# A change to a kernel

A Trainium2 kernel in Tile. Each change is traced through the code before it is run; then its result is given, and at the end why.

## The inputs

From the reference program:

~~~python
D_MODEL = 1024
BATCH = 1
SEQ = 512
DEPTH = 2
HEAD_DIM = 64
GRID_W = 64
ROPE_THETA = 10000.0
NORM_EPS = 1e-6
NEG_INF = -1e30
A_Q_HEADS = 8
A_KV_HEADS = 2
A_RADIUS = 128
B_PAIRS = ((128, 1), (512, 4), (2048, 16))
B_HEADS_PER_GROUP = 2
B_HEADS = B_HEADS_PER_GROUP * len(B_PAIRS)
C_HEADS = 4
C_QK_DIM = 32
C_V_DIM = 2 * C_QK_DIM
C_Q_BLOCK = 128
D_HEADS = 4
NA_ROWS = 8
NA_COLS = 16
D_MLP = 4 * D_MODEL
N_BRANCHES = 4
A_Q_COLS = A_Q_HEADS * HEAD_DIM
A_KV_COLS = A_KV_HEADS * HEAD_DIM
B_COLS = B_HEADS * HEAD_DIM
C_QK_COLS = C_HEADS * 2 * C_QK_DIM
C_V_COLS = C_HEADS * C_V_DIM
D_COLS = D_HEADS * HEAD_DIM
GATE_COLS = N_BRANCHES * D_MODEL
IN_SPLITS = (A_Q_COLS, A_KV_COLS, A_KV_COLS, B_COLS, B_COLS, B_COLS,
             C_QK_COLS, C_QK_COLS, C_V_COLS, D_COLS, D_COLS, D_COLS, GATE_COLS)
IN_COLS = sum(IN_SPLITS)
A_OUT = A_Q_HEADS * HEAD_DIM
B_OUT = B_HEADS_PER_GROUP * HEAD_DIM
C_OUT = C_HEADS * C_V_DIM
D_OUT = D_HEADS * HEAD_DIM
def setup_inputs(seed: int = 0) -> dict:
    key = jax.random.key(seed)
    ks = jax.random.split(key, 19)
    f32 = jnp.float32
    nrm = lambda kk, shape, sc: jax.random.normal(kk, shape, f32) * sc
    gain = lambda kk, shape: 1.0 + 0.02 * jax.random.normal(kk, shape, f32)
    return {
        "x": nrm(ks[0], (BATCH, SEQ, D_MODEL), 1.0),
        "attn_norm_g": gain(ks[1], (DEPTH, D_MODEL)),
        "w_in": nrm(ks[2], (DEPTH, D_MODEL, IN_COLS), D_MODEL ** -0.5),
        "a_qk_norm_g": gain(ks[3], (DEPTH, 2, HEAD_DIM)),
        "a_sink": nrm(ks[4], (DEPTH, A_Q_HEADS), 0.5),
        "b_qk_norm_g": gain(ks[5], (DEPTH, 2, HEAD_DIM)),
        "c_qk_norm_g": gain(ks[6], (DEPTH, 2, C_QK_DIM)),
        "c_lambda": nrm(ks[7], (DEPTH, 4, C_QK_DIM), 0.1),
        "c_subln_g": gain(ks[8], (DEPTH, C_V_DIM)),
        "d_qk_norm_g": gain(ks[9], (DEPTH, 2, HEAD_DIM)),
        "d_rel_bias": nrm(ks[10], (DEPTH, D_HEADS, 2 * NA_ROWS - 1, 2 * NA_COLS - 1), 0.1),
        "w_branch_a": nrm(ks[11], (DEPTH, A_OUT, D_MODEL), A_OUT ** -0.5),
        "w_branch_b": nrm(ks[12], (DEPTH, B_OUT, D_MODEL), B_OUT ** -0.5),
        "w_branch_c": nrm(ks[13], (DEPTH, C_OUT, D_MODEL), C_OUT ** -0.5),
        "w_branch_d": nrm(ks[14], (DEPTH, D_OUT, D_MODEL), D_OUT ** -0.5),
        "w_out": nrm(ks[15], (DEPTH, D_MODEL, D_MODEL), D_MODEL ** -0.5),
        "mlp_norm_g": gain(ks[16], (DEPTH, D_MODEL)),
        "w_up": nrm(ks[17], (DEPTH, D_MODEL, D_MLP), D_MODEL ** -0.5),
        "w_down": nrm(ks[18], (DEPTH, D_MLP, D_MODEL), D_MLP ** -0.5),
    }
def setup_inputs(seed=0):
    import zlib
    import numpy as np
    out = dict(_drawn_inputs(seed))
    spreads = {}
    factors = {'attn_norm_g': 2.954,
     'a_qk_norm_g': 8.0,
     'a_sink': 8.0,
     'b_qk_norm_g': 8.0,
     'c_qk_norm_g': 4.511,
     'c_subln_g': 5.106,
     'd_qk_norm_g': 8.0,
     'd_rel_bias': 6.527}
    for name, (base, spread) in spreads.items():
        noise = np.random.default_rng([zlib.crc32(name.encode()), seed]).standard_normal(out[name].shape)
        drawn = base * np.exp(spread * noise) if base else spread * noise
        out[name] = __import__('jax').numpy.asarray(drawn.astype(out[name].dtype))
    for name, factor in factors.items():
        out[name] = (out[name] * factor).astype(out[name].dtype)
    return out
~~~

## The kernel

This version passes the check below. Parts that the changes do not touch are left out, as marked.

~~~python
import math
from contextlib import ExitStack
import numpy as np
import concourse.bass as bass
import concourse.tile as tile
from concourse import mybir
from concourse.masks import make_identity
F32 = mybir.dt.float32
F32R = mybir.dt.float32r
I32 = mybir.dt.int32
AF = mybir.ActivationFunctionType
ALU = mybir.AluOpType
AX = mybir.AxisListType
PSUM = bass.MemoryType.PSUM
DRAM = bass.MemoryType.DRAM
P = 128
S = 512
NT = S // P
D = 1024
KD = D // P
DEPTH = 2
MLP = 4096
EPS = 1e-6
BIG = 1e30
TOP = 3.0e38
RSQRT_MAGIC = float(0x5F3759DF)
A_Q, A_K, A_V = 0, 512, 640
B_Q, B_K, B_V = 768, 1152, 1536
C_Q, C_K, C_V = 1920, 2176, 2432
D_Q, D_K, D_V = 2688, 2944, 3200
GATES = 3456
class Weights:
    def __init__(self):
        self.units = []
        self.size = 0
    def add(self, layer, name, k0, kk, segs):
        n = sum(w for _, w in segs)
        off = self.size
        self.units.append((off, layer, name, k0, kk, tuple(segs), n))
        self.size += P * kk * n
        return off, n
    def pack(self, mats):
        flat = np.empty(self.size, np.float32)
        for off, layer, name, k0, kk, segs, n in self.units:
            rows = mats[name][layer][k0 * P:(k0 + kk) * P].reshape(kk, P, -1)
            dst = flat[off:off + P * kk * n].reshape(P, kk, n)
            c = 0
            for s, w in segs:
                dst[:, :, c:c + w] = rows[:, :, s:s + w].transpose(1, 0, 2)
                c += w
        return flat
TOTAL_W = DEPTH * (D * 7552 + (512 + 128 + 256 + 256) * D + D * D + 2 * D * MLP)
NSTACK, NV, NPROB, NPT, NYS = 6, 3, 9, 5, 13
NQK = 4
CHAIN = 9.0
NPOOL = 5
NQS = 2
EVAC = 'act'
NLO, NHI, NRAW = 4, 4, 3
NLEFT, NRIGHT, NSPLIT = 3, 6, 2
BACKLOG = 1.0
STREAM = "D0 gD1 D1 A0 A1 gD2 zD2 gD0 zD0 zD1 B0 B1 B2 gA0 zA0 gA2 C0 zA2 gA1 zA1 C1 gB1 zB1 gC1 gB2 gB0 zB0 zB2 gC0 zC1 zC0 gC2 zC2"
class Job:
    def __init__(self, left):
        self.left = left
class Pair:
    def __init__(self, scored, done):
        self.turn, self.left, self.scored, self.done = 0, 2, scored, done
class Plan:
    def __init__(self):
        self.t = {"pe": 0.0, "dve": 0.0, "act": 0.0, "pool": 0.0}
        self.tasks = []
        self.free = {}
    def use(self, engine, us):
        self.t[engine] = max(self.t[engine], self.t["pe"]) + us
    def take(self, what, n=1):
        self.free[what] -= n
        assert self.free[what] >= 0, what
    def give(self, what, n=1):
        self.free[what] += n
    def has(self, what, n=1):
        return lambda: self.free[what] >= n
    def add(self, priority, gen):
        self.tasks.append([priority, len(self.tasks), gen, 0.0])
        self.tasks.sort(key=lambda x: (x[0], x[1]))
    def run(self):
        while self.tasks:
            best, wake = None, None
            for x in self.tasks:
                if callable(x[3]):
                    if x[3]():
                        best = x
                        break
                elif x[3] <= self.t["pe"]:
                    best = x
                    break
                else:
                    wake = x[3] if wake is None else min(wake, x[3])
            if best is None:
                assert wake is not None, "the plan cannot go on"
                self.t["pe"] = wake
                continue
            try:
                got = next(best[2])
            except StopIteration:
                self.tasks.remove(best)
                continue
            if callable(got):
                best[3] = got
            else:
                late = max(0.0, max(self.t["dve"], self.t["act"]) - self.t["pe"])
                best[3] = self.t["pe"] + BACKLOG * late + got if got else 0.0
def size(ap):
    n = 1
    for d in ap.shape[1:]:
        n *= d
    return n
def lambda_init(layer):
    return 0.8 - 0.6 * math.exp(-0.3 * layer)
class Net:
    def __init__(self, ctx, tc, ins, out, depth=DEPTH):
# ... lines 122 to 126 left out
        pool = lambda name, bufs, **kw: ctx.enter_context(tc.tile_pool(name=name, bufs=bufs, **kw))
        self.const = pool("const", 1)
        self.hp = pool("hp", 1)
        self.wp = pool("wp", 1)
        self.mm = pool("mm", 3, space=PSUM)
# ... lines 132 to 134 left out
    def setup(self):
        nc, c, I = self.nc, self.const, self.ins
        self.ident = c.tile([P, P], F32, name="ident")
        make_identity(nc, self.ident)
        self.ident_r = c.tile([P, P], F32R, name="ident_r")
        nc.vector.tensor_copy(self.ident_r, self.ident)
        self.rope64n = c.tile([P, 2, NT, 32], F32, name="rope64n")
        self.rope32n = c.tile([P, 2, NT, 16], F32, name="rope32n")
        nc.sync.dma_start(self.rope64n, I["rope64n"])
        nc.sync.dma_start(self.rope32n, I["rope32n"])
        self.blk = c.tile([P, 2], F32, name="blk")
# ... lines 146 to 148 left out
    def balanced_copy(self, out, in_):
        self.turn ^= 1
        if self.turn:
            self.nc.scalar.copy(out, in_)
        else:
            self.nc.vector.tensor_copy(out, in_)
    def act(self, n):
        self.plan.use("act", 0.06 + n / 1230)
    def dve(self, n, fast=False):
        self.plan.use("dve", 0.07 + n / (1920 if fast else 960))
    def pe(self, n):
        self.plan.t["pe"] += n / 2400
    def split(self, hi, lo, src):
        self.nc.scalar.copy(hi, src)
        self.nc.vector.tensor_tensor(lo, src, hi.bitcast(F32), op=ALU.subtract)
        self.act(size(src))
        self.dve(size(src))
    def transpose(self, out, in_):
        short = in_.dtype == F32R
        self.nc.tensor.transpose(out, in_, self.ident_r if short else self.ident)
        self.pe(128 if short else 256)
    def rsqrt(self, pool, ss, n, scale, tag, eng=None):
        nc = self.nc
        eng = eng or nc.gpsimd
        y = pool.tile([P, n], F32, name=f"rs_y_{tag}", tag=f"rs_y_{tag}")
        v = pool.tile([P, n], F32, name=f"rs_v_{tag}", tag=f"rs_v_{tag}")
        w = pool.tile([P, n], F32, name=f"rs_w_{tag}", tag=f"rs_w_{tag}")
        nc.vector.tensor_scalar(v, ss, scale, EPS, op0=ALU.mult, op1=ALU.add)
        nc.vector.tensor_scalar(y.bitcast(I32), v.bitcast(I32), -0.5, RSQRT_MAGIC, op0=ALU.mult, op1=ALU.add)
        for _ in range(3):
# ... lines 179 to 183 left out
    def unit(self, layer, name, k0, kk, segs):
        nc = self.nc
        off, n = self.W.add(layer, name, k0, kk, segs)
        raw = self.wp.tile([P, kk, n], F32, name="w_raw", tag="w_raw", bufs=NRAW)
        hi = self.wp.tile([P, kk, n], F32R, name="w_hi", tag="w_hi", bufs=NHI)
        lo = self.wp.tile([P, kk, n], F32R, name="w_lo", tag="w_lo", bufs=NLO)
# ... lines 190 to 195 left out
        return hi, lo
    def chunk(self, layer, name, k0, kt, segs, order=None):
        n = sum(w for _, w in segs)
        kk = max(1, min(kt, 768 // n))
        while kt % kk:
            kk -= 1
        got = []
        starts = range(0, kt, kk)
        if order:
            starts = sorted(starts, key=lambda k: max(order.index(k + j) for j in range(kk)))
        for k in starts:
            hi, lo = self.unit(layer, name, k0 + k, kk, segs)
            got += [(k + j, hi[:, j, :], lo[:, j, :]) for j in range(kk)]
        return got
    @staticmethod
    def col_chunks(start, total):
        c, left = start, total
        while left:
            w = 384 if left >= 384 else left
            yield c, w
            c += w
            left -= w
    def mm3(self, ps, st, mv, first, last):
        nc = self.nc
        nc.tensor.matmul(ps, st[0], mv[0], start=first, stop=False)
        nc.tensor.matmul(ps, st[0], mv[1], start=False, stop=False)
        nc.tensor.matmul(ps, st[1], mv[0], start=False, stop=last)
        self.pe(3 * size(mv[0]))
    def tm_steps(self, ps, act, toks, units):
        for i, (k, hi, lo) in enumerate(units):
            self.mm3(ps, (act[0][:, k, toks], act[1][:, k, toks]), (hi, lo), i == 0, i == len(units) - 1)
            if i % 2:
                yield 0
    def fm_steps(self, ps, act, units, c0, toks=slice(0, S)):
        for i, (k, hi, lo) in enumerate(units):
            self.mm3(ps, (hi[:, c0:c0 + P], lo[:, c0:c0 + P]), (act[0][:, k, toks], act[1][:, k, toks]),
                     i == 0, i == len(units) - 1)
            if i % 2:
                yield 0
    def tm_group(self, *args):
        for _ in self.tm_steps(*args):
            pass
    def fm_group(self, *args):
        for _ in self.fm_steps(*args):
            pass
    def squares(self, pool, x, ms):
        junk = pool.tile([P, x.shape[1]], F32, name="norm_sq", tag="norm_sq", bufs=1)
        self.nc.scalar.activation(junk, x, AF.Square, scale=D ** -0.5, accum_out=ms)
    def load_gain(self, pool, gain):
        g = pool.tile([P, D], F32, name="norm_g", tag="norm_g", bufs=1)
        self.nc.sync.dma_start(g, gain.partition_broadcast(P))
        return g
    def norm(self, pool, X, ms, g):
        nc = self.nc
        hi = self.hp.tile([P, KD, S], F32R, name="h_hi", tag="h_hi")
        lo = self.hp.tile([P, KD, S], F32R, name="h_lo", tag="h_lo")
        stt = nc.vector.scalar_tensor_tensor
        for t in range(NT):
            small = lambda name: pool.tile([P, 1], F32, name=name, tag=name, bufs=4)
            v, vh, y, w = small("norm_v"), small("norm_vh"), small("norm_y"), small("norm_w")
            nc.vector.tensor_scalar(v, ms[t][0], EPS, None, op0=ALU.add)
            for part in ms[t][1:]:
                nc.vector.tensor_tensor(v, v, part, op=ALU.add)
            nc.vector.tensor_scalar(y.bitcast(I32), v.bitcast(I32), -0.5, RSQRT_MAGIC, op0=ALU.mult, op1=ALU.add)
            nc.vector.tensor_scalar_mul(vh, v, -0.5)
            for _ in range(3):
                stt(w, y, y, vh, op0=ALU.mult, op1=ALU.mult)
                stt(y, w, 1.5, y, op0=ALU.add, op1=ALU.mult)
            for half in range(2):
                cs = slice(half * S, half * S + S)
                h = pool.tile([P, S], F32, name="norm_h", tag="norm_h", bufs=4)
                stt(h, X[t][:, cs], y, g[:, cs], op0=ALU.mult, op1=ALU.mult)
                ps = self.sps.tile([P, 4, P], F32, name="tp", tag="s")
                for j in range(4):
                    self.transpose(ps[:, j, :], h[:, j * P:(j + 1) * P])
                self.split(hi[:, half * 4:half * 4 + 4, t * P:(t + 1) * P],
                           lo[:, half * 4:half * 4 + 4, t * P:(t + 1) * P], ps)
        return hi, lo
    def load_gains(self, pool, layer):
        nc, I = self.nc, self.ins
        self.gain = {}
        for m, dh in (("a", 64), ("b", 64), ("c", 32), ("d", 64)):
            t = pool.tile([P, 2, dh], F32, name=f"gain_{m}", bufs=1)
# ... lines 279 to 281 left out
        self.sink = pool.tile([P, 8], F32, name="sink", bufs=1)
        nc.sync.dma_start(self.sink, I["a_sink"][layer].partition_broadcast(P))
        self.nsink = pool.tile([P, 8], F32, name="nsink", bufs=1)
        nc.vector.tensor_scalar_mul(self.nsink, self.sink, -1.0)
        lam = pool.tile([P, 4, 32], F32, name="lam", bufs=1)
        nc.sync.dma_start(lam.rearrange("p a d -> p (a d)"),
                          I["c_lambda"][layer].rearrange("a d -> (a d)").partition_broadcast(P))
        pr = pool.tile([P, 2, 32], F32, name="lam_pr", bufs=1)
        nc.vector.tensor_tensor(pr, lam[:, 0:4:2, :], lam[:, 1:4:2, :], op=ALU.mult)
        sm = pool.tile([P, 2], F32, name="lam_sm", bufs=1)
        nc.vector.tensor_reduce(sm, pr, axis=AX.X, op=ALU.add)
        ex = pool.tile([P, 2], F32, name="lam_ex", bufs=1)
        nc.scalar.activation(ex, sm, AF.Exp)
        self.nlam = pool.tile([P, 1], F32, name="nlam", bufs=1)
        nc.vector.tensor_tensor(self.nlam, ex[:, 1:2], ex[:, 0:1], op=ALU.subtract)
        nc.vector.tensor_scalar(self.nlam, self.nlam, -lambda_init(layer), None, op0=ALU.add)
        self.subln = pool.tile([P, 1], F32, name="subln", bufs=1)
        for half in range(2):
# ... lines 300 to 302 left out
    def rope_tables(self, pool, m, cs):
# ... lines 304 to 306 left out
        cg = pool.tile([P, NT, 2, dh], F32, name="cg", tag="cg", bufs=1)
        sg = pool.tile([P, NT, 2, dh], F32, name="sg", tag="sg", bufs=1)
# ... lines 309 to 319 left out
    def flat_gain(self, pool):
        g = self.gain["d"]
        t = pool.tile([P, 2, 64], F32, name="dgain", bufs=1)
        self.nc.vector.tensor_scalar_mul(t[:, 0, :], g[:, 0, :], -(64 ** -0.5))
        self.nc.vector.tensor_copy(t[:, 1, :], g[:, 1, :])
        return t
    def qk_norm(self, pool, ps, t, nq, nk, dh, rope=None, flat=None):
        nc = self.nc
        nh = nq + nk
        n = nh * dh
        hf = dh // 2
        qn = pool.tile([P, nh, dh], F32, name="qk_n", tag="qk_n", bufs=NQK)
        nc.scalar.copy(qn, ps[:, 0:n].rearrange("p (h d) -> p h d", d=dh))
        sq = pool.tile([P, nh, dh], F32, name="qk_sq", tag="qk_sq", bufs=2)
# ... lines 334 to 336 left out
        ss = pool.tile([P, nh], F32, name="qk_ss", tag="qk_ss", bufs=2)
# ... lines 338 to 357 left out
    def halves(self, pool, o, nq, nk, dh):
# ... lines 359 to 361 left out
        if dh == 64:
            b = pool.tile([P, nq + 2 * nk, 2 * dh], F32R, name="qk_s", tag="qk_s", bufs=NQS)
# ... lines 364 to 370 left out
        else:
            b = pool.tile([P, nq + nk, 3 * dh], F32R, name="qk_s", tag="qk_s", bufs=NQS)
# ... lines 373 to 376 left out
        for hi, one, lo, src_hi, src_lo in todo:
# ... lines 378 to 382 left out
    def project(self, pool, layer, job, order, segs, nq, nk, dh, rope=None, flat=None, plain=False, vcols=True):
        nc, plan = self.nc, self.plan
        nh = nq + nk
# ... lines 386 to 395 left out
        job.slots = count
# ... lines 397 to 401 left out
        units = self.chunk(layer, "in", 0, KD, segs)
        stacks = [pool.tile([P, 2, S], F32 if plain else F32R, name="stack", tag="stack", bufs=NSTACK) for _ in range(count)]
        at = {x: stacks[i // 2][0:rows, i % 2, :] for i, x in enumerate(blocks)}
# ... lines 405 to 413 left out
        if vcols:
            vt = pool.tile([P, NT, 4, 64], F32 if plain else F32R, name="v", tag="v", bufs=NV)
# ... lines 416 to 419 left out
        for t in range(NT):
            toks = slice(t * P, (t + 1) * P)
            tm_width = width if order != "col" else n
            ps = self.mm.tile([P, S], F32, name="mm", tag="mm")
# ... lines 424 to 436 left out
        if vcols and order == "col":
            ps = self.mm.tile([P, S], F32, name="mm", tag="mm")
# ... lines 439 to 442 left out
    def turn_heads(self, job, stacks, os, t, blocks, rows, order):
        yield CHAIN
        for s, st in enumerate(stacks):
            tp = self.sps.tile([P, 2, 2, P], os[0].dtype, name="tp", tag="s")
# ... lines 447 to 466 left out
    def evacuate(self, out, in_):
        if EVAC == "act" or EVAC == "bal" and self.plan.t["act"] <= self.plan.t["dve"]:
            self.nc.scalar.copy(out, in_)
            self.act(size(in_))
        else:
            self.nc.vector.tensor_copy(out, in_)
            self.dve(size(in_))
    def turn_values(self, pool, job, ps, vt):
        v_t = pool.tile([P, S], F32, name="v_t", tag="pt", bufs=NPT)
        self.nc.scalar.copy(v_t.rearrange("p (b g e) -> p g b e", b=4, e=4), ps.rearrange("p (g b e) -> p g b e", b=4, e=4))
        yield 0.5
        tp = self.sps.tile([P, NT, P], F32, name="tp", tag="s")
        for t in range(NT):
            self.transpose(tp[:, t, :], v_t[:, t * P:(t + 1) * P])
        for v in range(2):
            src = tp.rearrange("p t (h d) -> p t h d", d=64)[:, :, v, :]
            self.split(vt[:, :, 3 * v, :], vt[:, :, 1 + v, :], src)
        job.left -= 1
        yield 0
    def drop_heads(self, job, n=None):
        n = job.slots if n is None else n
        self.plan.give("stack", n)
        job.slots -= n
    def drop_values(self, job):
        self.plan.give("v", job.vslots)
    def scores(self, ps, q, ks, qc, kc):
        for i, k in enumerate(ks):
            self.nc.tensor.matmul(ps, q[:, qc], k[:, kc], start=i == 0, stop=i == len(ks) - 1)
            self.pe(size(ps))
    def values(self, pool, yp, prob_of, blocks, vt, half, first, last):
        nc = self.nc
        mm = nc.tensor.matmul
        queue = []
        def turn(kb, qbs):
            n = len(qbs) * P
            tp = self.sps.tile([P, S], F32, name="tp", tag="s")
            for i, qb in enumerate(qbs):
                self.transpose(tp[:, i * P:(i + 1) * P], prob_of(qb, kb))
            hi = pool.tile([P, S], F32R, name="pt_hi", tag="pt", bufs=NPT)
            lo = pool.tile([P, S], F32R, name="pt_lo", tag="pt", bufs=NPT)
            self.split(hi[:, 0:n], lo[:, 0:n], tp[:, 0:n])
            queue.append((kb, qbs[0] * P, n, hi, lo))
        def product(start, end):
            kb, q0, n, hi, lo = queue.pop(0)
            v = vt[:, kb, 2 * half:2 * half + 2, :].rearrange("p a d -> p (a d)")
            o = yp[:, q0:q0 + n]
            mm(o, v, hi[:, 0:n], start=start, stop=False, skip_group_check=True)
            mm(o, v, lo[:, 0:n], start=False, stop=end, skip_group_check=True)
            self.pe(2 * n)
# ... lines 516 to 521 left out
    def y_tiles(self, pool):
        return (pool.tile([P, S], F32R, name="y_hi", tag="ys", bufs=NYS),
                pool.tile([P, S], F32R, name="y_lo", tag="ys", bufs=NYS))
    def gather(self, pool, yp, y, half):
        here, there = (slice(64 * h, 64 * h + 64) for h in (half, 1 - half))
        rest = pool.tile([P, S], F32, name="y_rest", tag="prob2", bufs=1)
        self.nc.scalar.copy(rest[here, :], yp[there, :])
        self.nc.vector.tensor_tensor(y[here, :], yp[here, :], rest[here, :], op=ALU.add)
        self.act(S)
        self.dve(S)
    def may_store(self, m):
        return lambda: self.plan.free["ys"] >= 2
    def store(self, pool, m, src, back=lambda x: x):
        self.plan.take("ys", 2)
        self.need_y[m] -= 2
        y = self.y_tiles(pool)
        self.split(back(y[0]), back(y[1]), src)
        self.ys[m].append(y)
    def local_head(self, pool, m, pair, jobs, q, k, vt, mask_of, sink, half, back=None):
# ... lines 541 to 545 left out
        negm = pool.tile([P, NT], F32, name="negm", tag="negm", bufs=3)
        den = pool.tile([P, NT], F32, name="den", tag="den", bufs=3)
        probs = []
        for b in range(NT):
            k0, k1 = max(0, b - 1), min(NT, b + 2)
            n = (k1 - k0) * P
            sp = self.sps.tile([P, S], F32, name="s", tag="s")
            self.scores(sp[:, 0:n], q, k, slice(b * P, (b + 1) * P), slice(k0 * P, k1 * P))
            pr = pool.tile([P, S], F32, name="prob", tag="prob", bufs=NPROB)
# ... lines 555 to 567 left out
        if sink is not None:
            es = pool.tile([P, NT], F32, name="es", tag="es", bufs=2)
            nc.scalar.activation(es, negm, AF.Exp, bias=self.sink[:, sink:sink + 1])
            nc.vector.tensor_tensor(den, den, es, op=ALU.add)
        rd = pool.tile([P, NT], F32, name="rden", tag="rden", bufs=3)
        nc.vector.reciprocal(rd, den)
        for b, (pr, k0, n) in enumerate(probs):
# ... lines 575 to 579 left out
        yp = self.yps.tile([P, S], F32, name="y", tag="y")
        if half == 0:
            pair.turn += 0.5
        at = lambda qb, kb: probs[qb][0][:, (kb - probs[qb][1]) * P:(kb - probs[qb][1] + 1) * P]
# ... lines 584 to 586 left out
        if half == 0:
            yield plan.has("prob")
            plan.take("prob")
            pair.y = pool.tile([P, S], F32, name="y_sum", tag="prob", bufs=NPROB)
# ... lines 591 to 601 left out
    def mixer_a(self, pool, layer):
        nc, plan = self.nc, self.plan
        memo = {}
        def rope():
            if "r" not in memo:
                memo["r"] = self.rope_tables(pool, "a", self.rope64n)
            return memo["r"]
        order = [0, 4, 1, 5, 2, 6, 3, 7]
        jobs = [Job(2 + 1), Job(2 + 1)]
        chunks = [
            self.project(pool, layer, jobs[0], "nat", [(A_Q + 64 * h, 64) for h in order[:2]] + [(A_K, 128), (A_V, 128)],
                         2, 2, 64, rope),
            self.project(pool, layer, jobs[1], "nat", [(A_Q + 64 * h, 64) for h in order[2:]], 6, 0, 64, rope, vcols=False),
        ]
        def mask_of():
            if "m" not in memo:
                memo["m"] = pool.tile([P, 384], F32, name="mask_a", tag="mask", bufs=1)
                nc.sync.dma_start(memo["m"], self.ins["mask_a"])
            mask = memo["m"]
            return lambda b, k0: mask[:, (k0 - b + 1) * P:(min(NT, b + 2) - b + 1) * P]
        for p in range(4):
            def scored(p=p):
                self.drop_heads(jobs[1 if p else 0], 1)
                if p == 3:
                    self.drop_heads(jobs[0])
# ... lines 627 to 631 left out
    def mixer_d(self, pool, layer):
        nc, plan, I = self.nc, self.plan, self.ins
        flat = self.flat_gain(pool)
        jobs = [Job(2 + 1), Job(2 + 1)]
        chunks = []
        for p in range(2):
# ... lines 638 to 640 left out
            def mask_of(half, p=p, pair=pair):
                if half == 0:
                    pair.full = pool.tile([P, 2, 896], F32, name="d_full", tag="mask", bufs=1)
                    for h in range(2):
                        nc.sync.dma_start(pair.full[:, h, :], I["mask_d"])
                        plan.take("prob")
                        bias = pool.tile([P, 384], F32, name="d_bias", tag="prob", bufs=NPROB)
# ... lines 648 to 662 left out
        def rope():
            if "r" not in memo:
                memo["r"] = self.rope_tables(pool, "b", self.rope64n)
            return memo["r"]
        jobs = [Job(2 + 1) for _ in range(3)]
        chunks = []
# ... lines 669 to 673 left out
    def dilated(self, pool, jobs):
        nc, plan = self.nc, self.plan
        yield lambda: all(j.left == 0 for j in jobs) and plan.free["prob"] >= 6
        mask = pool.tile([P, 896 + 256], F32, name="mask_b", tag="mask", bufs=1)
# ... lines 678 to 680 left out
        for i in range(2):
# ... lines 682 to 684 left out
            den = pool.tile([P, NT, 2], F32, name="den2", tag="den2", bufs=2)
            dsum = pool.tile([P, NT], F32, name="den", tag="den", bufs=3)
            rd = pool.tile([P, NT], F32, name="rden", tag="rden", bufs=3)
            wide = []
            thin = [pool.tile([P, 2, 2 * P], F32, name="prob_n", tag="prob", bufs=NPROB) for _ in range(2)]
            for c in range(NT):
                cs = slice(c * P, (c + 1) * P)
                sp = self.sps.tile([P, S], F32, name="s", tag="s")
# ... lines 693 to 697 left out
                sq = self.sps.tile([P, S], F32, name="s", tag="s")
# ... lines 699 to 702 left out
                m0 = pool.tile([P, 2], F32, name="negm2", tag="negm2", bufs=4)
                pw = pool.tile([P, S], F32, name="prob", tag="prob", bufs=NPROB)
# ... lines 705 to 727 left out
            yp = self.yps.tile([P, S], F32, name="y", tag="y")
# ... lines 729 to 731 left out
            for g in (1, 2):
                tp = self.sps.tile([P, S], F32, name="tp", tag="s")
                for c in range(NT):
                    self.transpose(tp[:, c * P:(c + 1) * P], thin[c // 2][:, c % 2, (g - 1) * P:g * P])
                pt = pool.tile([P, S], F32, name="pt_p", tag="pt", bufs=NPT)
# ... lines 737 to 748 left out
            if i == 0:
                plan.take("prob")
                y = pool.tile([P, S], F32, name="y_sum", tag="prob", bufs=NPROB)
# ... lines 752 to 762 left out
        def rope():
            if "r" not in memo:
                memo["r"] = self.rope_tables(pool, "c", self.rope32n)
            return memo["r"]
        jobs = [Job(2 + 1) for _ in range(2)]
        chunks = []
# ... lines 769 to 775 left out
    def differential(self, pool, job, pair, i):
# ... lines 777 to 780 left out
        for b in range(NT):
            negm = pool.tile([P, 2], F32, name="negm2", tag="negm2", bufs=4)
            den = pool.tile([P, 2], F32, name="denc", tag="denc", bufs=3)
            sps = [self.sps.tile([P, S], F32, name="s", tag="s") for _ in range(2)]
# ... lines 785 to 787 left out
            for c in range(2):
                nc.vector.tensor_reduce(negm[:, c:c + 1], sps[c], axis=AX.X, op=ALU.min)
                pr = pool.tile([P, S], F32, name="prob", tag="prob", bufs=NPROB) if c == 0 else \
                    pool.tile([P, S], F32, name="prob2", tag="prob2", bufs=1)
# ... lines 792 to 795 left out
            rd = pool.tile([P, 2], F32, name="rdenc", tag="rdenc", bufs=3)
# ... lines 797 to 811 left out
        yp = self.yps.tile([P, S], F32, name="y", tag="y")
# ... lines 813 to 817 left out
        if i == 0:
            plan.take("prob")
            pair.y = pool.tile([P, S], F32, name="y_sum", tag="prob", bufs=NPROB)
# ... lines 821 to 827 left out
        ysq = pool.tile([P, S], F32, name="c_y2", tag="prob2", bufs=1)
# ... lines 829 to 831 left out
        sp = self.sps.tile([P, S], F32, name="s", tag="s")
# ... lines 833 to 835 left out
        ms = pool.tile([P, 2 * NT], F32, name="c_ms", tag="c_ms", bufs=2)
        nc.vector.tensor_copy(ms, sp[:, 0:2 * NT])
        r = self.rsqrt(pool, ms, 2 * NT, 1.0 / 64, "c")
        rb = pool.tile([P, 2 * NT, 64], F32, name="c_rb", tag="prob2", bufs=1)
# ... lines 840 to 842 left out
        tp = self.sps.tile([P, NT, P], F32, name="tp", tag="s")
# ... lines 844 to 849 left out
    def gates(self, pool, layer, m, c0, w):
        nc, plan = self.nc, self.plan
        units = self.chunk(layer, "in", 0, KD, [(GATES + m * D + c0, w)])
        for f in range(0, w, P):
# ... lines 854 to 856 left out
            gp = self.mm.tile([P, S], F32, name="mm", tag="mm")
            yield from self.fm_steps(gp, self.hT, units, f)
            sg = pool.tile([P, S], F32, name="sig", tag="ys", bufs=NYS)
# ... lines 860 to 862 left out
    def branch(self, pool, layer, m, c0, w, merged, turn):
# ... lines 864 to 866 left out
        units = self.chunk(layer, f"branch_{'abcd'[m]}", 0, len(ys), [(c0, w)])
        for f in range(0, w, P):
            ft = (c0 + f) // P
            sg = self.sig[m][c0 + f]
            zp = self.mm.tile([P, S], F32, name="mm", tag="mm")
# ... lines 872 to 887 left out
    def attention(self, layer):
        nc, tc, I, plan = self.nc, self.tc, self.ins, self.plan
        with tc.tile_pool(name=f"attn{layer}", bufs=1) as pool:
            self.load_gains(pool, layer)
            merged = pool.tile([P, KD, S], F32, name="merged")
# ... lines 893 to 916 left out
            def all_of():
                for x in stream:
                    yield from x
            plan.add(5, all_of())
            plan.run()
            hi = self.hp.tile([P, KD, S], F32R, name="m_hi", tag="h_hi")
            lo = self.hp.tile([P, KD, S], F32R, name="m_lo", tag="h_lo")
            for f in self.merges:
                nc.scalar.activation(hi[:, f, :], merged[:, f, :], AF.Copy, scale=0.5)
                nc.vector.scalar_tensor_tensor(lo[:, f, :], merged[:, f, :], 0.5, hi[:, f, :].bitcast(F32),
                                               op0=ALU.mult, op1=ALU.subtract)
        return hi, lo
    def add_rows(self, pool, X, act, layer, name, k0, ms=None, order=None, out=None):
        nc = self.nc
        chunks = list(self.col_chunks(0, D)) if ms is None else [(0, 256), (256, 384), (640, 384)]
        for i, (c0, w) in enumerate(chunks):
            units = self.chunk(layer, name, k0, KD, [(c0, w)], order)
            for t in range(NT):
                ps = self.mm.tile([P, S], F32, name="mm", tag="mm")
                self.tm_group(ps[:, 0:w], act, slice(t * P, (t + 1) * P), units)
                x = X[t][:, c0:c0 + w]
                nc.vector.tensor_tensor(x, x, ps[:, 0:w], op=ALU.add)
                if out is not None:
                    nc.sync.dma_start(out[t * P:(t + 1) * P, c0:c0 + w], x)
                if ms is not None:
                    part = pool.tile([P, 1], F32, name=f"ms{i}", tag=f"ms{i}", bufs=4)
                    self.squares(pool, x, part)
                    ms[t].append(part)
    def up(self, pool, layer, j, u):
        nc = self.nc
        for c0, w in self.col_chunks(0, D):
            units = self.chunk(layer, "up", 0, KD, [(j * D + c0, w)])
            tiles = [self.mm.tile([P, S], F32, name="mm", tag="mm") for _ in range(w // P)] if j == 0 and c0 == 0 else None
            if tiles:
                for ts in (slice(0, S // 2), slice(S // 2, S)):
                    for f in range(w // P):
                        self.fm_group(tiles[f][:, ts], self.hT, units, f * P, ts)
            for f in range(0, w, P):
                ft = (c0 + f) // P
                if tiles:
                    ps = tiles[f // P]
                else:
                    ps = self.mm.tile([P, S], F32, name="mm", tag="mm")
                    self.fm_group(ps, self.hT, units, f)
                r = pool.tile([P, S], F32, name="relu", tag="relu", bufs=2)
                nc.scalar.activation(r, ps, AF.Relu)
                nc.scalar.activation(u[:, ft, :], r, AF.Square)
                yield
    def left_sums(self, pool, x, eng):
        h, kh = S // 2, KD // 2
        x11, x12, x21, x22 = x[:, 0:kh, 0:h], x[:, kh:, 0:h], x[:, 0:kh, h:], x[:, kh:, h:]
        def put(src):
            hi = pool.tile([P, kh, h], F32R, name="l_hi", tag="l_hi", bufs=NLEFT)
            lo = pool.tile([P, kh, h], F32R, name="l_lo", tag="l_lo", bufs=NLEFT)
            self.split(hi, lo, src)
            return hi, lo
        def total(a, b, op):
            s = pool.tile([P, kh, h], F32, name="l_sum", tag="l_sum", bufs=2)
            eng.tensor_tensor(s, a, b, op=op)
            return s
        yield put(x11)
        s1 = total(x21, x22, ALU.subtract)
        yield put(s1)
        s2 = total(s1, x11, ALU.subtract)
        yield put(s2)
        yield put(total(s2, x12, ALU.add))
        yield put(total(x11, x21, ALU.subtract))
        yield put(x12)
        yield put(x22)
    def right_sums(self, pool, layer, name, k0, eng):
        nc = self.nc
        kk, n = 2, D // 2
        def load(kh, nh):
            got = []
            for k in range(k0 + kh * 4, k0 + kh * 4 + 4, kk):
                off, _ = self.W.add(layer, name, k, kk, [(nh * n, n)])
                raw = pool.tile([P, kk, n], F32, name="r_raw", tag="r_raw", bufs=NRIGHT)
                nc.sync.dma_start(raw, self.ins["wflat"][off:off + P * kk * n].rearrange("(p k n) -> p k n", p=P, k=kk))
                got.append(raw)
            return got
        def put(raws):
            got = []
            for raw in raws:
                hi = pool.tile([P, kk, n], F32R, name="r_hi", tag="r_hi", bufs=NSPLIT)
                lo = pool.tile([P, kk, n], F32R, name="r_lo", tag="r_lo", bufs=NSPLIT)
                self.split(hi, lo, raw)
                got += [(hi[:, k, :], lo[:, k, :]) for k in range(kk)]
            return got
        def add(to, of):
            for a, b in zip(to, of):
                eng.tensor_tensor(a, a, b, op=ALU.add)
        w11 = load(0, 0)
        yield put(w11)
        w12 = load(0, 1)
        add(w11, w12)
        yield put(w11)
        w22 = load(1, 1)
        add(w11, w22)
        yield put(w11)
        yield put(w22)
        add(w12, w22)
        yield put(w12)
        w21 = load(1, 0)
        yield put(w21)
        add(w11, w21)
        yield put(w11)
    def add_product(self, pool, X, x, layer, name, k0, alone, ms=None, out=None):
        nc = self.nc
        n = D // 2
        bank = {}
        def onto(t, nh, ps, op, last=False):
            x = X[t][:, nh * n:nh * n + n]
            nc.vector.tensor_tensor(x, x, ps, op=op)
            if last and out is not None:
                nc.sync.dma_start(out[t * P:(t + 1) * P, nh * n:nh * n + n], x)
            if last and ms is not None:
                part = pool.tile([P, 1], F32, name=f"ms{len(ms[t])}", tag=f"ms{len(ms[t])}", bufs=4)
                self.squares(pool, x, part)
                ms[t].append(part)
        eng = nc.gpsimd if alone else nc.vector
        left, right = self.left_sums(pool, x, nc.vector), self.right_sums(pool, layer, name, k0, eng)
        for p, ((hi, lo), w) in enumerate(zip(left, right)):
            if p in (0, 1):
                bank[p] = [self.sps.tile([P, S], F32, name="u", tag="s") for _ in range(2)]
            ps = bank[p % 2] if p < 5 else [self.mm.tile([P, S], F32, name="mm", tag="mm") for _ in range(2)]
            fresh = p in (0, 1, 5, 6)
            for k, (whi, wlo) in enumerate(w):
                first, end = fresh and k == 0, k == len(w) - 1
                for q in range(2):
                    toks = slice(q * P, (q + 1) * P)
                    for i, (a, b) in enumerate(((hi, whi), (hi, wlo), (lo, whi))):
                        nc.tensor.matmul(ps[q], a[:, k, toks], b, start=first and i == 0, stop=end and i == 2,
                                         skip_group_check=True)
                        self.pe(n)
            for q in range(2):
                if p == 0:
                    onto(q, 0, ps[q], ALU.add)
                elif p == 1:
                    onto(2 + q, 1, ps[q], ALU.add)
                elif p == 2:
                    onto(q, 1, ps[q], ALU.subtract)
                elif p == 3:
                    onto(q, 1, ps[q], ALU.add, True)
                elif p == 4:
                    onto(2 + q, 0, ps[q], ALU.add)
                    onto(2 + q, 1, ps[q], ALU.subtract, True)
                elif p == 5:
                    onto(q, 0, ps[q], ALU.add, True)
                else:
                    onto(2 + q, 0, ps[q], ALU.add, True)
            yield
    def run(self):
        nc, tc, I = self.nc, self.tc, self.ins
        x_dram = [I["x"][t * P:(t + 1) * P, :] for t in range(NT)]
        with tc.tile_pool(name="first", bufs=1) as pool:
            X = [pool.tile([P, D], F32, name=f"x0_{t}") for t in range(NT)]
            nc.sync.dma_start(X[0], x_dram[0])
            g = self.load_gain(pool, I["attn_norm_g"][0])
            for t in range(1, NT):
                nc.sync.dma_start(X[t], x_dram[t])
            self.setup()
            ms = []
            for t in range(NT):
                ms.append([pool.tile([P, 1], F32, name="ms0", tag="ms0", bufs=4)])
                self.squares(pool, X[t], ms[t][0])
            self.hT = self.norm(pool, X, ms, g)
        for layer in range(self.depth):
            act = self.attention(layer)
            last = layer == self.depth - 1
            with tc.tile_pool(name=f"mlp{layer}", bufs=1) as pool:
                X = [pool.tile([P, D], F32, name=f"x_{t}") for t in range(NT)]
                for t in range(NT):
                    nc.sync.dma_start(X[t], x_dram[t])
                g = self.load_gain(pool, I["mlp_norm_g"][layer])
                ms = [[] for _ in range(NT)]
                self.add_rows(pool, X, act, layer, "out", 0, ms, self.merges)
                self.hT = self.norm(pool, X, ms, g)
                if not last:
                    g = self.load_gain(pool, I["attn_norm_g"][layer + 1])
                prev = None
                for j in range(4):
                    u = pool.tile([P, KD, S], F32, name="u", tag="u", bufs=2)
                    for _ in self.up(pool, layer, j, u):
                        if prev is not None:
                            next(prev, None)
                    end = j == 3
                    ms = [[] for _ in range(NT)] if end and not last else None
                    prev = self.add_product(pool, X, u, layer, "down", j * KD, end, ms, self.out if end and last else None)
                for _ in prev:
                    pass
                if not last:
                    xs = self.dram.tile([S, D], F32, name=f"x_save{layer}")
                    x_dram = [xs[t * P:(t + 1) * P, :] for t in range(NT)]
                    for t in range(NT):
                        nc.sync.dma_start(x_dram[t], X[t])
                    self.hT = self.norm(pool, X, ms, g)
PLACE = np.arange(S)
TOKEN = PLACE // P * P + 4 * (PLACE % 32) + PLACE % P // 32
GRID = np.stack([TOKEN[16 * (np.arange(P) // 4) + 4 * b + np.arange(P) % 4] for b in range(NT)])
GRID_ROW, GRID_COL = GRID // 64, GRID % 64
def constants():
    def rope(tokens, dim):
        inv = (np.float32(10000.0) ** (-np.arange(0, dim, 2, dtype=np.float32) / np.float32(dim))).astype(np.float32)
        ang = (tokens[..., None].astype(np.float32) * inv).astype(np.float32)
        return np.ascontiguousarray(np.stack([np.cos(ang), np.sin(ang)], axis=1).astype(np.float32))
# ... lines 1122 to 1128 left out
    parts = []
    for b, k0, n in ((1, 0, 3), (0, 0, 2), (3, 2, 2)):
# ... lines 1131 to 1136 left out
def relative(bias):
    n, h = bias.shape[:2]
    dr = GRID_ROW[0:3].reshape(1, -1) - GRID_ROW[1][:, None] + 7
    dc = GRID_COL[0:3].reshape(1, -1) - GRID_COL[1][:, None] + 15
    wide = np.concatenate([bias.reshape(n, h, -1), np.zeros((n, h, 1), bias.dtype)], axis=2)
    return np.ascontiguousarray(wide[:, :, np.where((dc >= 0) & (dc < 31), dr * 31 + dc, 15 * 31)])
SMALL = ["attn_norm_g", "a_qk_norm_g", "a_sink", "b_qk_norm_g", "c_qk_norm_g", "c_lambda", "c_subln_g",
         "d_qk_norm_g", "mlp_norm_g"]
def kernel(**inputs):
# ... lines 1146 to 1151 left out
    ins = {k: nc.dram_tensor(f"in_{k}", s, F32, kind="ExternalInput").ap() for k, s in shapes.items()}
    out = nc.dram_tensor("out_y", (S, D), F32, kind="ExternalOutput").ap()
# ... lines 1154 to 1164 left out
~~~

## The check

Each version is built for the chip and then run in the instruction-level simulator with its race detector on. The run must end, and the outputs must be finite and agree with the reference within bounds. A version can fail by a data race, a semaphore race, a deadlock, NaN or inf, wrong values, a read of memory that it has not written, or a refusal by the build. The simulator fills memory that was never written with NaN and refuses most reads of bytes that still belong to an earlier tile. Tile gives a tile its slot at its first write; tiles of one tag take their slots in the order in which the code first writes them, while other ready work may be reordered; a deadlock over slots is found when the kernel is built.

## Change 1, to the kernel above

~~~diff
--- before.py
+++ after.py
@@ -57,7 +57,7 @@
 NQS = 2
 EVAC = 'act'
 NLO, NHI, NRAW = 4, 4, 3
-NLEFT, NRIGHT, NSPLIT = 3, 6, 2
+NLEFT, NRIGHT, NSPLIT = 8, 6, 2
 BACKLOG = 1.0
 STREAM = "D0 gD1 D1 A0 A1 gD2 zD2 gD0 zD0 zD1 B0 B1 B2 gA0 zA0 gA2 C0 zA2 gA1 zA1 C1 gB1 zB1 gC1 gB2 gB0 zB0 zB2 gC0 zC1 zC0 gC2 zC2"
 class Job:
@@ -245,7 +245,7 @@
         g = pool.tile([P, D], F32, name="norm_g", tag="norm_g", bufs=1)
         self.nc.sync.dma_start(g, gain.partition_broadcast(P))
         return g
-    def norm(self, pool, X, ms, g):
+    def norm(self, pool, X, ms, g, tag="norm_h", bufs=2):
         nc = self.nc
         hi = self.hp.tile([P, KD, S], F32R, name="h_hi", tag="h_hi")
         lo = self.hp.tile([P, KD, S], F32R, name="h_lo", tag="h_lo")
@@ -261,9 +261,10 @@
             for _ in range(3):
                 stt(w, y, y, vh, op0=ALU.mult, op1=ALU.mult)
                 stt(y, w, 1.5, y, op0=ALU.add, op1=ALU.mult)
+            both = pool.tile([P, 2, S], F32, name=tag, tag=tag, bufs=bufs)
             for half in range(2):
                 cs = slice(half * S, half * S + S)
-                h = pool.tile([P, S], F32, name="norm_h", tag="norm_h", bufs=4)
+                h = both[:, half, :]
                 stt(h, X[t][:, cs], y, g[:, cs], op0=ALU.mult, op1=ALU.mult)
                 ps = self.sps.tile([P, 4, P], F32, name="tp", tag="s")
                 for j in range(4):
@@ -926,14 +927,14 @@
                 nc.vector.scalar_tensor_tensor(lo[:, f, :], merged[:, f, :], 0.5, hi[:, f, :].bitcast(F32),
                                                op0=ALU.mult, op1=ALU.subtract)
         return hi, lo
-    def add_rows(self, pool, X, act, layer, name, k0, ms=None, order=None, out=None):
+    def add_rows(self, pool, X, act, layer, name, k0, ms=None, order=None, out=None, chunks=((0, 256), (256, 384), (640, 384))):
         nc = self.nc
-        chunks = list(self.col_chunks(0, D)) if ms is None else [(0, 256), (256, 384), (640, 384)]
         for i, (c0, w) in enumerate(chunks):
             units = self.chunk(layer, name, k0, KD, [(c0, w)], order)
             for t in range(NT):
                 ps = self.mm.tile([P, S], F32, name="mm", tag="mm")
-                self.tm_group(ps[:, 0:w], act, slice(t * P, (t + 1) * P), units)
+                for k, (row, hi, lo) in enumerate(units):
+                    self.mm3(ps[:, 0:w], act(row, t), (hi, lo), k == 0, k == KD - 1)
                 x = X[t][:, c0:c0 + w]
                 nc.vector.tensor_tensor(x, x, ps[:, 0:w], op=ALU.add)
                 if out is not None:
@@ -962,16 +963,16 @@
                 nc.scalar.activation(r, ps, AF.Relu)
                 nc.scalar.activation(u[:, ft, :], r, AF.Square)
                 yield
+    def left_split(self, pool, src):
+        hi, lo = (pool.tile([P, KD // 2, S // 2], F32R, name=x, tag="left", bufs=NLEFT) for x in ("l_hi", "l_lo"))
+        self.split(hi, lo, src)
+        return hi, lo
     def left_sums(self, pool, x, eng):
         h, kh = S // 2, KD // 2
         x11, x12, x21, x22 = x[:, 0:kh, 0:h], x[:, kh:, 0:h], x[:, 0:kh, h:], x[:, kh:, h:]
-        def put(src):
-            hi = pool.tile([P, kh, h], F32R, name="l_hi", tag="l_hi", bufs=NLEFT)
-            lo = pool.tile([P, kh, h], F32R, name="l_lo", tag="l_lo", bufs=NLEFT)
-            self.split(hi, lo, src)
-            return hi, lo
+        put = lambda src: self.left_split(pool, src)
         def total(a, b, op):
-            s = pool.tile([P, kh, h], F32, name="l_sum", tag="l_sum", bufs=2)
+            s = pool.tile([P, kh, h], F32, name="l_sum", tag="left", bufs=NLEFT)
             eng.tensor_tensor(s, a, b, op=op)
             return s
         yield put(x11)
@@ -1020,21 +1021,14 @@
         yield put(w21)
         add(w11, w21)
         yield put(w11)
-    def add_product(self, pool, X, x, layer, name, k0, alone, ms=None, out=None):
+    def add_product(self, pool, X, x, layer, name, k0):
         nc = self.nc
         n = D // 2
         bank = {}
-        def onto(t, nh, ps, op, last=False):
+        def onto(t, nh, ps, op):
             x = X[t][:, nh * n:nh * n + n]
             nc.vector.tensor_tensor(x, x, ps, op=op)
-            if last and out is not None:
-                nc.sync.dma_start(out[t * P:(t + 1) * P, nh * n:nh * n + n], x)
-            if last and ms is not None:
-                part = pool.tile([P, 1], F32, name=f"ms{len(ms[t])}", tag=f"ms{len(ms[t])}", bufs=4)
-                self.squares(pool, x, part)
-                ms[t].append(part)
-        eng = nc.gpsimd if alone else nc.vector
-        left, right = self.left_sums(pool, x, nc.vector), self.right_sums(pool, layer, name, k0, eng)
+        left, right = self.left_sums(pool, x, nc.vector), self.right_sums(pool, layer, name, k0, nc.vector)
         for p, ((hi, lo), w) in enumerate(zip(left, right)):
             if p in (0, 1):
                 bank[p] = [self.sps.tile([P, S], F32, name="u", tag="s") for _ in range(2)]
@@ -1056,14 +1050,14 @@
                 elif p == 2:
                     onto(q, 1, ps[q], ALU.subtract)
                 elif p == 3:
-                    onto(q, 1, ps[q], ALU.add, True)
+                    onto(q, 1, ps[q], ALU.add)
                 elif p == 4:
                     onto(2 + q, 0, ps[q], ALU.add)
-                    onto(2 + q, 1, ps[q], ALU.subtract, True)
+                    onto(2 + q, 1, ps[q], ALU.subtract)
                 elif p == 5:
-                    onto(q, 0, ps[q], ALU.add, True)
+                    onto(q, 0, ps[q], ALU.add)
                 else:
-                    onto(2 + q, 0, ps[q], ALU.add, True)
+                    onto(2 + q, 0, ps[q], ALU.add)
             yield
     def run(self):
         nc, tc, I = self.nc, self.tc, self.ins
@@ -1089,27 +1083,32 @@
                     nc.sync.dma_start(X[t], x_dram[t])
                 g = self.load_gain(pool, I["mlp_norm_g"][layer])
                 ms = [[] for _ in range(NT)]
-                self.add_rows(pool, X, act, layer, "out", 0, ms, self.merges)
-                self.hT = self.norm(pool, X, ms, g)
+                mine = lambda k, t: tuple(x[:, k, t * P:(t + 1) * P] for x in act)
+                self.add_rows(pool, X, mine, layer, "out", 0, ms, self.merges)
+                self.hT = self.norm(pool, X, ms, g, "r_raw", NRIGHT)
                 if not last:
                     g = self.load_gain(pool, I["attn_norm_g"][layer + 1])
                 prev = None
                 for j in range(4):
                     u = pool.tile([P, KD, S], F32, name="u", tag="u", bufs=2)
-                    for _ in self.up(pool, layer, j, u):
-                        if prev is not None:
+                    for i, _ in enumerate(self.up(pool, layer, j, u)):
+                        if prev is not None and (j < 3 or i):
                             next(prev, None)
-                    end = j == 3
-                    ms = [[] for _ in range(NT)] if end and not last else None
-                    prev = self.add_product(pool, X, u, layer, "down", j * KD, end, ms, self.out if end and last else None)
-                for _ in prev:
-                    pass
+                    if j < 3:
+                        prev = self.add_product(pool, X, u, layer, "down", j * KD)
+                parts = {}
+                for kh in range(2):
+                    for th in range(2):
+                        parts[kh, th] = self.left_split(pool, u[:, 4 * kh:4 * kh + 4, th * (S // 2):(th + 1) * (S // 2)])
+                act = lambda k, t: tuple(x[:, k % 4, t % 2 * P:t % 2 * P + P] for x in parts[k // 4, t // 2])
+                ms = [[] for _ in range(NT)] if not last else None
+                self.add_rows(pool, X, act, layer, "down", 3 * KD, ms, None, self.out if last else None, ((0, S), (S, S)))
                 if not last:
                     xs = self.dram.tile([S, D], F32, name=f"x_save{layer}")
                     x_dram = [xs[t * P:(t + 1) * P, :] for t in range(NT)]
                     for t in range(NT):
                         nc.sync.dma_start(x_dram[t], X[t])
-                    self.hT = self.norm(pool, X, ms, g)
+                    self.hT = self.norm(pool, X, ms, g, "r_raw", NRIGHT)
 PLACE = np.arange(S)
 TOKEN = PLACE // P * P + 4 * (PLACE % 32) + PLACE % P // 32
 GRID = np.stack([TOKEN[16 * (np.arange(P) // 4) + 4 * b + np.arange(P) % 4] for b in range(NT)])
~~~

### Trace

1. Hunks in diff order.
 - `NLEFT` goes from 3 to 8.
 - `norm` takes `tag` and `bufs`; one `both` tile [P,2,512] per token block replaces two `norm_h` tiles [P,512].
 - `add_rows` takes `chunks` as an argument, with default widths 256, 384, 384. It takes `act` as a function, and `mm3` is called directly with `(row, hi, lo)`.
 - `left_split` is new; `l_hi`, `l_lo` and `l_sum` all share tag `left`.
 - `add_product` loses `alone`, `ms`, `out` and `last`; the right-hand sums always use the vector engine.
 - `run`: only blocks j=0..2 use `add_product`. Block 3 of the down product goes through `add_rows` with chunks `((0, S), (S, S))` and operands from four `left_split` calls. The two MLP `norm` calls use tag `r_raw` with 6 slots.

2. Space. In the MLP pool, `l_hi` 3×4 KiB + `l_lo` 3×4 KiB + `l_sum` 2×4 KiB = 32 KiB becomes `left` 8×4 KiB = 32 KiB. `norm_h` (4×2 KiB) goes away there, because `both` sits in `r_raw`, whose tiles were already [P,2,512]. In the first pool, 4×2 KiB becomes 2×4 KiB. No growth, so no space refusal arises here.

3. `norm`. `h = both[:, half, :]` is written by `stt` over its 512 columns and then read by four transposes. Each half is written before it is read. With 2 slots in the first pool, block t=2 takes the slot of t=0 after its transposes, and those depend only on `sps` banks. Closed.

4. The `left` ring inside `add_product`. The order is: x11 hi, lo (1,2); s1 (3); its hi, lo (4,5); s2 (6); hi, lo (7,8); s3 (9); hi, lo (10,11); x11−x21 (12); hi, lo (13,14); x12 (15,16); x22 (17,18). Does any tile wait for a slot whose last reader comes after it? Tile 9 needs one slot; tiles 1 and 2 free after product 0's matmuls. Tile 3 (s1) is last read in writing s2, tile 6. Tile 6 (s2) is last read by the write of tile 9, and by then slots 1 to 5 can be free. Tiles 10 to 18 reuse slots of earlier sums and of earlier products, whose matmuls come earlier on the PE. No cycle.

5. Generator trips. `up` yields 3+3+2 = 8 times; `add_product` yields 7 times, since `left_sums` and `right_sums` both yield 7 pairs. For j=1 and j=2, eight `next` calls finish it. For j=3, `(j < 3 or i)` skips i=0 and leaves seven calls. The seventh runs p=6, both `onto` calls included, and stops at the final `yield`. Nothing is lost when `prev` is dropped.

6. Indices of the last block. `u[:, 4*kh:4*kh+4, th*256:...]` is [P,4,256]. `act(k, t)` takes `parts[k // 4, t // 2]`, row `k % 4`, columns `t % 2 * P`. For k=5, t=3 that is parts[1,1], row 1, columns 128:256, which are tokens 384:512. Correct. `chunk` returns k relative to `k0`, so `row` runs 0..7 and the weights come from rows 24..31. The four splits use 8 `left` tiles, exactly 8 slots, all live until the end of `add_rows`; product 2 has freed its own by then. Closed.

7. Weight slots in the last block. Does `chunk` at width 512 fit `NHI = NLO = 4`? The line is `kk = max(1, min(kt, 768 // n))`.
 - For n=384: 768//384 = 2, so kk=2 and 8/2 = 4 units.
 - For n=256: 768//256 = 3, lowered to 2 by `while kt % kk`, so 4 units.
 - For n=512: 768//512 = 1, so kk=1 and 8 units.

 Each unit allocates one `w_hi` (4 slots) and one `w_lo` (4 slots). Slots are counted by tile, so a tile of 512 columns still takes a whole one. The middle lines of `unit` are left out, but both allocations and `return hi, lo` are printed.

8. Who frees the first `w_hi`? In `add_rows`, `units` is built for the whole column chunk, and then `for t in range(NT)` walks all eight units on each trip:
 - t=0 reads units 0,1,2,3 and then needs unit 4.
 - Unit 4's `w_hi` is the fifth of its tag and needs one of units 0..3 released.
 - Unit 0 is read by t=0, t=1, t=2 and t=3 (`mm3(ps[:, 0:w], act(row, t), (hi, lo), ...)`), so it is released only after t=3, k=0.
 - In code order, t=3, k=0 follows t=0, k=4, which itself waits for unit 4. That is a cycle.

9. Could reordering of ready work open it by running k=0..3 for t=0..3 first? Each t takes a `ps` from `self.mm`, which is `pool("mm", 3, space=PSUM)`. Trips t=0,1,2 could each run k=0..3 and fill the three banks. The tile of t=3 needs one of them back, and a bank is released only after its `tensor_tensor` onto `X[t]`, which needs k=7. Those need units 4..7, which need unit 0 released, which needs t=3. The cycle stands on every order.

10. Does the first `add_rows` ("out") share this? Its widths are 256, 384, 384, giving 4 units each and exactly 4 slots, so it fits. `mine` slices `act` as `tm_steps` did. With `self.merges` as order, `row` carries the right k and `k == 0` is the enumeration index, so the start flag falls on the first matmul issued.

11. Remaining items. `ps[:, 0:512]` is one full 2 KiB bank, within the limit of one bank per matmul output that the Trainium skill's PSUM page gives. `squares` on [P,512] has a junk tile of matching size. `ms0` and `ms1` have four slots per tag, whose earlier tiles are done after `norm`.

12. Weighing. The only fault found is steps 7 to 9: eight weight units must be live together in four slots, with only three `mm` banks. It is reached in layer 0's final `add_rows`, and no schedule avoids it. Slot deadlocks are found when the kernel is built, so the forecast is a deadlock there, before any value is computed.

Verdict before the run: it deadlocks (chance of passing: 3 in 100).

### Result

The version deadlocked.

~~~text
DeadlockException: Deadlock detected!
Tile w_hi_9260 (needed by I-9263, InstTensorCopy from kernel.py::162) is waiting for a slot of tag 'w_hi' (without tag= or offset=, a tile's tag is its name) of pool 'wp' (bufs=4); all of that tag's slots are held by w_hi_9236, w_hi_9242, w_hi_9248, w_hi_9254.
Tile w_raw_9277 (needed by I-9280, InstDMACopy from kernel.py::190) is waiting for a slot of tag 'w_raw' (without tag= or offset=, a tile's tag is its name) of pool 'wp' (bufs=3); all of that tag's slots are held by w_raw_9259, w_raw_9265, w_raw_9271.
Tile mm_9370 (needed by I-9371, InstMatmult from kernel.py::220) is waiting for a slot of tag 'mm' (without tag= or offset=, a tile's tag is its name) of pool 'mm' (bufs=3); all of that tag's slots are held by mm_9283, mm_9312, mm_9341.
If the tiles on a line above must be live at the same time, raise bufs= for their tag or give some of them another tag.
  line 1153, in kernel: with tile.TileContext(nc, schedule_with_timeline_sim=True) as tc, ExitStack() as ctx:
~~~

## Trying a fix

Steps 7 to 9 found it: w_hi_9260 is unit 4, waiting on the four tiles of units 0 to 3; w_raw_9277 waits on three raws, and mm_9370, the bank of t=3, on three held banks. A repair needs at most four units per column chunk; the default widths give that.

~~~diff
--- before.py
+++ after.py
@@ -1103,5 +1103,5 @@
                 act = lambda k, t: tuple(x[:, k % 4, t % 2 * P:t % 2 * P + P] for x in parts[k // 4, t // 2])
                 ms = [[] for _ in range(NT)] if not last else None
-                self.add_rows(pool, X, act, layer, "down", 3 * KD, ms, None, self.out if last else None, ((0, S), (S, S)))
+                self.add_rows(pool, X, act, layer, "down", 3 * KD, ms, None, self.out if last else None)
                 if not last:
                     xs = self.dram.tile([S, D], F32, name=f"x_save{layer}")
~~~

Widths 256, 384 and 384 each give kk=2, so four units fill the four w_hi and four w_lo slots, as in the "out" call. The chunks cover 1024 columns, and the packed weight total is unchanged. A unit holds at most 768 elements per partition, as before, and ms2 already exists. The remaining risk is a fault hidden behind the deadlock, in the left ring or the r_raw tiles of norm; both recount cleanly, so passing is likely. Chance of passing: 91 in 100.

The patched version passed the check.

The run confirms that the patched version builds and passes, though it was not run on a chip. The patch cures the fault and keeps block 3 on `add_rows` with the `left_split` operands. It gives up the two 512-wide chunks for three narrower ones. "A repair needs at most four units per column chunk" is too strong: eight slots for `w_hi` and `w_lo` would also hold them, given space. No other printed call passes 512-wide chunks.

## Why change 1 failed

A tag has only `bufs` slots, as the message states, so tiles that must be live together have to fit in that number. In `add_rows` every token block rereads all units of a column chunk, so a chunk may have no more units than `NHI` and `NLO` allow unless all four token blocks can advance together, and `mm` has three banks.

Before the change no printed call broke this. `col_chunks` stops at 384 columns, the "out" call used widths of 256 and 384, and the down product took its weights through `right_sums`, which does not call `chunk`.

On a chip. The build stops while the instructions are being ordered, so no program exists and nothing reaches a chip.

The trace in hindsight. The forecast was right, by the true cause. Steps 7 to 9 decided it, and they hold: the units against the slots, and the `mm` banks that stop reordering from opening the cycle. The message adds a wait on `w_raw`, which the trace did not name; that wait follows from the first. Step 7 mentions left-out lines of `unit`, but its count rests on the printed allocations. Steps 3 to 6 closed doubts about `both`, the `left` ring, the generator trips and the `parts` indices; the patched version keeps all of that code, so its pass settles them for the simulator.

To carry over. When a change alters the column chunks, the weight slots or the PSUM banks of a loop that rereads all its weight units for every token block, recompute how many units `chunk` makes for each column chunk. Compare that count with the slots of their tag, and check whether the PSUM banks let all token blocks advance together.
